# A change to a kernel

A Trainium2 kernel in Tile. Each change is traced through the code before it is run; then its result is given, and at the end why.

## The inputs

From the reference program:

~~~python
D_MODEL = 2048
BATCH = 1
SEQ = 256
DEPTH = 1
SSM_WIDTH = D_MODEL // 2
SSM_GROUP = 16
SSM_GROUPS = SSM_WIDTH // SSM_GROUP
SSM_STATE = 64
DT_MIN = 0.001
DT_MAX = 0.1
ATTN_HEADS = 8
HEAD_DIM = 128
ATTN_WIDTH = ATTN_HEADS * HEAD_DIM
MOBA_BLOCK = 256
MOBA_TOPK = 3
Q_BLOCK = 128
REL_BUCKETS = 32
REL_MAX_DIST = 128
D_FF = 4 * D_MODEL
N_MOD = 6
EPS = 1e-6
NEG_INF = -1e30
IN_WIDTH = SSM_WIDTH + 3 * ATTN_WIDTH + 2 * D_MODEL
kernel_name = "hybrid_s5_moba_gated_block"
_drawn_inputs = setup_inputs
def setup_inputs(seed: int = 0) -> dict:
    key = jax.random.key(seed)
    ks = jax.random.split(key, 24)
    f32 = jnp.float32
    nrm = lambda k, shape, s: jax.random.normal(k, shape, f32) * s
    n_idx = jnp.arange(SSM_STATE, dtype=f32)
    a_re = -0.5 + nrm(ks[4], (DEPTH, SSM_GROUPS, SSM_STATE), 0.01)
    a_im = math.pi * n_idx + nrm(ks[5], (DEPTH, SSM_GROUPS, SSM_STATE), 0.01)
    log_dt = jax.random.uniform(ks[6], (DEPTH, SSM_GROUPS), f32,
                                math.log(DT_MIN), math.log(DT_MAX))
    return {
        "x": nrm(ks[0], (BATCH, SEQ, D_MODEL), 1.0),
        "c": nrm(ks[1], (BATCH, D_MODEL), 1.0),
        "rel_bias": nrm(ks[2], (REL_BUCKETS, ATTN_HEADS), 0.5),
        "w_ada": nrm(ks[3], (DEPTH, D_MODEL, N_MOD * D_MODEL), 0.5 * D_MODEL ** -0.5),
        "b_ada": nrm(ks[7], (DEPTH, N_MOD * D_MODEL), 0.02),
        "norm_mix_g": 1.0 + nrm(ks[8], (DEPTH, D_MODEL), 0.02),
        "w_in": nrm(ks[9], (DEPTH, D_MODEL, IN_WIDTH), D_MODEL ** -0.5),
        "ssm_a_re": a_re,
        "ssm_a_im": a_im,
        "ssm_log_dt": log_dt,
        "ssm_b_re": nrm(ks[10], (DEPTH, SSM_GROUPS, SSM_STATE, SSM_GROUP), (2 * SSM_GROUP) ** -0.5),
        "ssm_b_im": nrm(ks[11], (DEPTH, SSM_GROUPS, SSM_STATE, SSM_GROUP), (2 * SSM_GROUP) ** -0.5),
        "ssm_c_re": nrm(ks[12], (DEPTH, SSM_GROUPS, SSM_GROUP, SSM_STATE), (2 * SSM_STATE) ** -0.5),
        "ssm_c_im": nrm(ks[13], (DEPTH, SSM_GROUPS, SSM_GROUP, SSM_STATE), (2 * SSM_STATE) ** -0.5),
        "ssm_d": nrm(ks[14], (DEPTH, SSM_WIDTH), 1.0),
        "w_glu": nrm(ks[15], (DEPTH, SSM_WIDTH, SSM_WIDTH), SSM_WIDTH ** -0.5),
        "b_glu": nrm(ks[16], (DEPTH, SSM_WIDTH), 0.02),
        "w_proj_ssm": nrm(ks[17], (DEPTH, SSM_WIDTH, D_MODEL), SSM_WIDTH ** -0.5),
        "w_proj_attn": nrm(ks[18], (DEPTH, ATTN_WIDTH, D_MODEL), ATTN_WIDTH ** -0.5),
        "w_out": nrm(ks[19], (DEPTH, D_MODEL, D_MODEL), D_MODEL ** -0.5),
        "norm_mlp_g": 1.0 + nrm(ks[20], (DEPTH, D_MODEL), 0.02),
        "w_ff1": nrm(ks[21], (DEPTH, D_MODEL, D_FF), D_MODEL ** -0.5),
        "w_ff2": nrm(ks[22], (DEPTH, D_FF, D_MODEL), D_FF ** -0.5),
        "norm_final_g": 1.0 + nrm(ks[23], (D_MODEL,), 0.02),
    }
def setup_inputs(seed=0):
    import zlib
    import numpy as np
    out = dict(_drawn_inputs(seed))
    spreads = {}
    factors = {'rel_bias': 3.412,
     'norm_mix_g': 8.0,
     'ssm_a_re': 64.0,
     'ssm_a_im': 64.0,
     'ssm_log_dt': 64.0,
     'ssm_b_re': 64.0,
     'ssm_b_im': 64.0,
     'ssm_c_re': 64.0,
     'ssm_c_im': 64.0,
     'w_glu': 2.732,
     'b_glu': 64.0,
     'norm_mlp_g': 6.184,
     'norm_final_g': 8.323}
    for name, (base, spread) in spreads.items():
        noise = np.random.default_rng([zlib.crc32(name.encode()), seed]).standard_normal(out[name].shape)
        drawn = base * np.exp(spread * noise) if base else spread * noise
        out[name] = __import__('jax').numpy.asarray(drawn.astype(out[name].dtype))
    for name, factor in factors.items():
        out[name] = (out[name] * factor).astype(out[name].dtype)
    return out
~~~

## The kernel

This version passes the check below. Parts that the changes do not touch are left out, as marked.

~~~python
import math
from contextlib import ExitStack, nullcontext
import numpy as np
import concourse.bacc as bacc
import concourse.bass as bass
import concourse.tile as tile
from concourse import mybir
from concourse.bass_utils import run_bass_kernel_spmd as _run
from concourse.masks import make_identity
F32 = mybir.dt.float32
F32R = mybir.dt.float32r
I32 = mybir.dt.int32
AF = mybir.ActivationFunctionType
OP = mybir.AluOpType
AX = mybir.AxisListType
P = 128
S = 256
D = 2048
KT = D // P
DFF = 8192
H = 8
EPS = 1e-6
NEG = -1e30
MAGIC = 12582912.0
LOG2E = 1.4426950408889634
LN2H = 0.693145751953125
LN2L = math.log(2.0) - LN2H
INV2PI = 1.0 / (2.0 * math.pi)
PI1 = 6.28125
PI2 = float(np.float32(np.round((2 * math.pi - PI1) * 2.0 ** 20) / 2.0 ** 20))
PI3 = 2 * math.pi - PI1 - PI2
SIN2PI = 2.0 * math.pi * (1.0 - 2.0 ** -21)
GELU_A = math.sqrt(0.044715)
GELU_B = math.sqrt(2.0 / math.pi)
VL = 383
OFF = 300
HOT = 4000
OF1 = 3000
SR1 = .3
SR2 = 1.4
SC = 1.0
NS = 2
SL = 6
R1 = 1.65
R2 = .95
R3 = .25
RS0 = .7
RS1 = .25
RS2 = .7
GR = (4, 6, 6)
PP = ((), (4,), (7,))
RAT = 1.5
RSS = .43
RPA = .75
RWO = .55
RM = .55
NP = 4
TW = 9
def _bucket_onehot():
    d = np.arange(256)
    nf = np.maximum(d, 1).astype(np.float32)
    large = 16 + (np.log(nf / np.float32(16)) / np.float32(math.log(8.0)) * np.float32(16)).astype(np.int32)
    b = np.where(d < 16, d, np.minimum(large, 31))
    oh = np.zeros((32, VL), np.float32)
    oh[b, 255 - d] = 1.0
    return oh
class Kern:
    def __init__(self, ctx, tc, a, out):
        self.tc, self.nc, self.a, self.out = tc, tc.nc, a, out
        e = ctx.enter_context
        self.cp = e(tc.tile_pool(name="cp", bufs=1))
        self.big = e(tc.tile_pool(name="big", bufs=1))
        self.wp = e(tc.tile_pool(name="wp", bufs=3))
        self.ps = e(tc.tile_pool(name="ps", bufs=1, space=bass.MemoryType.PSUM))
        self.dr = e(tc.tile_pool(name="dr", bufs=1, space=bass.MemoryType.DRAM))
        self.lanes = {}
        self.early = True
        self.last = self.gate = self.hgate = self.agate = None
        self.gates = []
        self.done = []
    def hot(self):
        return self.tc.high_priority(offset=HOT)
    def bank(self, name):
        return self.ps.tile([P, 512], F32, name=name, tag="mm", bufs=5)
    def aux(self, name):
        return self.ps.tile([P, 512], F32, name=name, tag="ax", bufs=3)
    def tmp(self, name):
        return self.bank(name) if self.early else self.aux(name)
    def slot(self, tag, shape, dt=F32, name=None):
        return self.big.tile(shape, dt, name=name or tag, tag=tag, bufs=1)
    def a2(self, name):
        self.ahl = self.slot("AHL", [P, KT, 2, S], F32R, name=name)
        self.ah, self.al = self.ahl[:, :, 0, :], self.ahl[:, :, 1, :]
    def after(self, ins=None):
        return self.tc.issue_after(ins.ins) if ins else nullcontext()
    def pin(self, ins):
        return self.tc.keep_in_program_order(ins)
    def lane(self, name, jobs, rate, credit=0.0):
        self.lanes[name] = [list(jobs), rate, credit]
    def step(self):
        for ln in self.lanes.values():
            ln[2] = min(ln[2] + ln[1], 3.0)
            while ln[0] and ln[2] >= 1.0:
                ln[2] -= 1.0
                ln[0].pop(0)()
    def flush(self, *names):
        for n in names or list(self.lanes):
            while self.lanes[n][0]:
                self.lanes[n][0].pop(0)()
    def load(self, src, kt, c0):
        w = self.wp.tile([P, 1024], F32, name="wraw", tag="wraw", bufs=7)
        self.last = self.nc.sync.dma_start(w, src[kt * P:(kt + 1) * P, c0:c0 + 1024])
        return w
    def split(self, hi, lo, src):
        with self.after(self.hgate):
            h = self.nc.scalar.copy(hi, src)
        with self.after(self.gate):
            s = self.nc.vector.tensor_sub(lo, src, hi.bitcast(F32))
        self.done.append((s, h))
        return s
    def stream(self, src, kts, c0, homes=None):
        for n, kt in enumerate(kts):
            with self.tc.high_priority(offset=OFF):
                w = self.load(src, kt, c0)
                if homes and n in homes:
                    hi, lo = homes[n]()
                else:
                    hi = self.wp.tile([P, 1024], F32R, name="whi", tag="whi", bufs=4)
                    lo = self.wp.tile([P, 1024], F32R, name="wlo", tag="wlo", bufs=4)
                self.gate, self.hgate = self.gates.pop(0) if self.gates else (None, None)
                self.split(hi, lo, w)
                self.gate = self.hgate = None
            yield kt, hi, lo
            self.step()
    def gemm_t(self, src, kts, c0, xh, xl, koff=0, mid=None):
        nc = self.nc
        banks = [self.bank(f"pt{b}") for b in range(4)]
        n = len(kts)
        for i, (kt, hi, lo) in enumerate(self.stream(src, kts, c0)):
            kx = kt - koff
            turn = None
            if isinstance(mid, dict):
                turn = mid[i]() if i in mid else None
            elif mid and i == n // 2:
                mid()
            for blk in range(8):
                o = banks[blk // 2][:, (blk % 2) * S:(blk % 2 + 1) * S]
                c = slice(blk * P, (blk + 1) * P)
                st, sp = i == 0 and blk % 2 == 0, i == n - 1
                with self.after(turn):
                    nc.tensor.matmul(o, hi[:, c], xh[:, kx, :], start=st, stop=False, skip_group_check=True)
                nc.tensor.matmul(o, hi[:, c], xl[:, kx, :], start=False, stop=False, skip_group_check=True)
                self.mm = nc.tensor.matmul(o, lo[:, c], xh[:, kx, :], start=False, stop=sp, skip_group_check=True)
        return banks
    def stream2(self, src, kts, c0):
        for k0 in kts[::2]:
            with self.tc.high_priority(offset=OFF):
                w = self.wp.tile([P, 1024], F32, name="wraw", tag="wraw", bufs=7)
                self.last = self.nc.sync.dma_start(
                    w.rearrange("p (k n) -> p k n", k=2),
                    src[k0 * P:(k0 + 2) * P, c0:c0 + 512].rearrange("(k p) n -> p k n", p=P))
                hi = self.wp.tile([P, 1024], F32R, name="whi", tag="whi", bufs=4)
                lo = self.wp.tile([P, 1024], F32R, name="wlo", tag="wlo", bufs=4)
                self.gate, self.hgate = self.gates.pop(0) if self.gates else (None, None)
                self.split(hi, lo, w)
                self.gate = self.hgate = None
            yield k0, hi, lo
            self.step()
    def gemm_w(self, src, kts, c0, x2):
        nc = self.nc
        banks = [self.bank(f"pw{b}") for b in range(4)]
        n = len(kts) // 2
        for i, (k0, hi, lo) in enumerate(self.stream2(src, kts, c0)):
            for b in range(4):
                for k in range(2):
                    c = slice(k * 512 + b * P, k * 512 + (b + 1) * P)
                    nc.tensor.matmul(banks[b], hi[:, c], x2[:, k0 + k].rearrange("p h s -> p (h s)"),
                                     start=i + k == 0, stop=False, skip_group_check=True)
                    self.mm = nc.tensor.matmul(banks[b][:, 0:S], lo[:, c], x2[:, k0 + k, 0, :], start=False,
                                               stop=i == n - 1 and k == 1, skip_group_check=True)
        return banks
    def homes(self, at, tags):
        st, out = {}, {}
        def pair(tag, j, n):
            if j == 0:
                st[tag] = self.slot(tag, [P, n, 2, 1024], F32R, name="w" + tag)
            return st[tag][:, j, 0], st[tag][:, j, 1]
        for tag in tags:
            n = {"VT": 2, "QT": 2, "AHL": 4}.get(tag, 1)
            for j in range(n):
                out[at] = lambda tag=tag, j=j, n=n: pair(tag, j, n)
                at += 1
        return out
    def gemm_h(self, src, kts, c0, xh, xl, homes, tail, side=3, turns=((), ())):
        nc = self.nc
        banks = [self.bank(f"pn{b}") for b in range(4)]
        n = len(kts)
        def dot(t, s, i, kt, hi, lo):
            at = [z for j, z in turns[t] if i >= j][-1:]
            o, tk, c = banks[t * 2 + s], slice(t * P, (t + 1) * P), slice(s * 512, (s + 1) * 512)
            with self.after(self.turned[at[0]] if at else last):
                nc.tensor.matmul(o, xh[:, kt, tk], hi[:, c], start=i == 0, stop=False)
            nc.tensor.matmul(o, xl[:, kt, tk], hi[:, c], start=False, stop=False)
            self.mm = nc.tensor.matmul(o, xh[:, kt, tk], lo[:, c], start=False, stop=i == n - 1)
        held, last = [], None
        for i, unit in enumerate(self.stream(src, kts, c0, homes)):
            for t in range(2):
                if t and i >= n - tail:
                    held.append((i,) + unit)
                    continue
                for s in range(2):
                    dot(t, s, i, *unit)
        last = self.mm
        yield banks
        for u in held[:tail - side]:
            for s in range(2):
                dot(1, s, *u)
        for s in range(2):
            for u in held[tail - side:]:
                dot(1, s, *u)
        yield banks
    def gemm_e(self, src, kts, c0, xh, xl, homes, koff):
        nc = self.nc
        n = len(kts)
        def dot(o, t, c, i, kt, hi, lo, last=None):
            tk, kx = slice(t * P, (t + 1) * P), kt - koff
            with self.after(last):
                nc.tensor.matmul(o, xh[:, kx, tk], hi[:, c], start=i == 0, stop=False)
            nc.tensor.matmul(o, xl[:, kx, tk], hi[:, c], start=False, stop=False)
            self.mm = nc.tensor.matmul(o, xh[:, kx, tk], lo[:, c], start=False, stop=i == n - 1)
        first = [(self.bank("pe0"), slice(0, 512)), (self.aux("pe1"), slice(512, 1024))]
        held = []
        for i, unit in enumerate(self.stream(src, kts, c0, homes)):
            held.append((i,) + unit)
            for o, c in first:
                dot(o, 0, c, *held[-1])
        last = self.mm
        yield first
        then = []
        for name, c in (("pe2", slice(0, 512)), ("pe3", slice(512, 768)), ("pe4", slice(768, 1024))):
            o = (self.aux(name) if name == "pe3" else self.bank(name))[:, 0:c.stop - c.start]
            for u in held:
                dot(o, 1, c, *u, last=last)
            then.append((o, c))
        yield then
    def gemm_n(self, src, kts, c0, xh, xl, koff=0, tail=1):
        nc = self.nc
        banks = [self.bank(f"pn{b}") for b in range(4)]
        n = len(kts)
        held, prev = [], None
        for i, unit in enumerate(self.stream(src, kts, c0)):
# ... lines 252 to 270 left out
    def ada_first(self, j, half, done):
# ... lines 272 to 275 left out
        def load(i):
            w = st[i] = self.wp.tile([P, 1024], F32, name="wraw", tag="wraw", bufs=7)
            with self.after(self.last):
                ld = nc.sync.dma_start(w, self.a["wan"][j, half, i])
            if self.early:
                self.last = ld
# ... lines 282 to 297 left out
        def spread():
            pc = self.tmp("adac")
            with self.after(None if half < 2 else self.mm):
                for k in range(2):
                    self.adac = nc.tensor.matmul(pc[:, k:k + 1], st["acc"][:, k * P:(k + 1) * P],
                                                 (self.ones if half < 2 else self.one)[:, 0:1], start=True, stop=True)
            done(pc[:, 0:2])
        units = [(lambda i=i: load(i), lambda i=i: total(i)) for i in range(4)]
        return units if half < 2 else units + [(lambda: None, spread)]
    def ada_job(self, vec, k0, n, done):
        nc, v = self.nc, self.nc.vector
        pc = self.cp.tile([P, 2 * n], F32, name="pc", tag=f"pc{n}", bufs=3)
        st = {}
        def load(i):
            w = st[i] = self.wp.tile([P, 1024], F32, name="wraw", tag="wraw", bufs=7)
            r0 = vec * D + (k0 + i // 2) * P
            with self.after(self.last):
                ld = nc.sync.dma_start(w, self.a["wat"][r0:r0 + P, (i % 2) * 1024:(i % 2 + 1) * 1024])
            if self.early:
                self.last = ld
        def total(i):
            w = st.pop(i)
            with self.after(self.agate or (None if self.early else self.done[-1][0])):
                v.scalar_tensor_tensor(w, w, 1.0, self.cb[:, (i % 2) * 1024:(i % 2 + 1) * 1024], op0=OP.mult,
                                       op1=OP.mult, accum_out=pc[:, i:i + 1])
            if i == 2 * n - 1:
                s = self.cp.tile([P, n], F32, name="pcs", tag=f"pcs{n}", bufs=2)
                v.tensor_add(s, pc[:, 0::2], pc[:, 1::2])
                done(s)
        return [(lambda i=i: load(i), lambda i=i: total(i)) for i in range(2 * n)]
    def ahead(self, units):
        def job(i):
            if i < len(units):
                units[i][0]()
            if i:
                units[i - 1][1]()
        return [lambda i=i: job(i) for i in range(len(units) + 1)]
    def ada_bcast(self, cols, dst, gate=None):
        p = self.aux("adab")
        for i in range(4):
            with self.after(gate):
                self.nc.tensor.transpose(p[:, i * P:(i + 1) * P], cols[:, i:i + 1].to_broadcast([P, P]), self.ident)
        self.nc.scalar.copy(dst, p)
    def col(self, name, n):
        return self.cp.tile([P, n], F32, name=name, tag=name)
# ... lines 343 to 363 left out
    def rows(self):
        nc, a = self.nc, self.a
        self.cols = self.col("cols", 136)
        nc.gpsimd.dma_start(self.cols, a["cols"])
        self.gmix = self.cols[:, 0:16]
        self.gmlp = self.cols[:, 16:32]
        self.bglu = self.cols[:, 32:40]
        self.bada = [self.cols[:, 40 + 16 * i:56 + 16 * i] for i in range(6)]
    def load_x(self):
        self.x = self.slot("X16", [P, 2, D], name="x")
        def piece(t, c):
            with self.after(None if self.early else self.last):
                self.nc.sync.dma_start(self.x[:, t, c], self.a["x"][0, t * P:(t + 1) * P, c])
        return [lambda t=t, c=c: piece(t, slice(c, c + 1024)) for c in (0, 1024) for t in range(2)]
    def rstd(self, ss, n, name):
        nc = self.nc
        v = self.cp.tile([P, n], F32, name=name + "v", tag=name + "v")
        s = self.cp.tile([P, n], F32, name=name + "s", tag=name + "s")
        t = self.cp.tile([P, n], F32, name=name + "t", tag=name + "t")
        nc.vector.tensor_scalar(v, ss, 1.0 / D, EPS, op0=OP.mult, op1=OP.add)
        self.sq_last = nc.scalar.activation(s, v, AF.Sqrt)
        nc.vector.reciprocal(s, s)
        nc.vector.scalar_tensor_tensor(t, s, -0.5, s, op0=OP.mult, op1=OP.mult)
        nc.vector.tensor_mul(t, t, v)
        self.rs_last = nc.vector.scalar_tensor_tensor(s, t, 1.5, s, op0=OP.add, op1=OP.mult)
        return s
# ... lines 390 to 406 left out
    def make_h1(self, kts, A, B):
        nc, v = self.nc, self.nc.vector
        for ks in self.pairs(kts):
            o = slice(ks[0], ks[-1] + 1)
            x = self.x[:, o, :]
            with self.after(None if self.early else self.done[-1][0]):
                v.tensor_mul(x, x, self.R[:, None, :].to_broadcast([P, 2, S]))
            h = self.big.tile([P, 2, S], F32, name="htmp", tag="htmp", bufs=1)
            for k, kt in enumerate(ks):
                nc.scalar.activation(h[:, k, :], self.x[:, kt, :], AF.Identity, scale=A[:, kt:kt + 1],
                                     bias=B[:, kt:kt + 1])
            self.split(self.ah[:, o, :], self.al[:, o, :], h)
    def bias_prep(self):
# ... lines 420 to 422 left out
        rb = self.cp.tile([32, H], F32, name="rb", tag="rb")
# ... lines 424 to 431 left out
        self.scr = self.dr.tile([P, VL], F32, name="scr")
        nc.gpsimd.dma_start(self.scr, vec)
    def bias_load(self):
        self.tz = self.slot("S5", [P, H, S], name="tz")
        s = self.scr
        for g in range(8):
            src = bass.AP(tensor=s.tensor, offset=s.offset + 127 - 16 * g, ap=[[H * VL - 1, 16], [VL, H], [1, S]])
            self.nc.gpsimd.dma_start(self.tz[16 * g:16 * g + 16], src)
# ... lines 440 to 460 left out
    def ssm_params(self):
# ... lines 462 to 497 left out
        AB = self.col("AB", 128)
        A = AB.rearrange("p (c k j) -> p c k j", c=2, k=2)
# ... lines 500 to 528 left out
    def ssm_load(self):
        self.spar = self.s4[:, 0:96]
        self.nc.gpsimd.dma_start(self.spar, self.a["spar"][:, 0:96])
        self.d2 = self.col("d2", 32)
        self.nc.gpsimd.dma_start(self.d2, self.a["spar"][:, 96:128])
    def ssm_load_bc(self):
        self.cmp = self.slot("S5", [P, 4, 32, 16], name="cmp")
        self.ct = self.rt0[:, 0:1024].rearrange("p (i j c) -> p i j c", i=2, c=16)
        with self.after(self.last):
            self.nc.sync.dma_start(self.cmp[:, 0:2], self.a["bt"])
        with self.after(self.last):
            self.nc.sync.dma_start(self.ct, self.a["ct"])
    def ssm_cc(self):
        self.cc = self.slot("QT", [P, 2, 32, 4, 16], name="cc")
        for i in range(2):
            self.nc.scalar.activation(self.cc[:, i, :, 0, :], self.ct[:, i], AF.Copy, scale=1.0 - 2.0 * i)
# ... lines 545 to 559 left out
    def parts(self, build, part):
        ops = []
        def job(i):
            if i == 0:
                ops.extend(build(part))
            with self.after(self.done[-1][0]):
                for op in ops[2 * i:2 * i + 2]:
                    op()
        return [lambda i=i: job(i) for i in range(3)]
# ... lines 569 to 582 left out
    def ssm_build2(self, i, b):
        nc = self.nc
        self.VT = self.bp.rearrange("p i j s c -> p i j (s c)")
        p = self.aux("trv")
        for k in range(8):
            for h in range(2):
                q = slice(64 * h, 64 * h + 64)
                nc.tensor.matmul(p[q, k * 64:(k + 1) * 64], self.VT[q, i, 8 * b + k, :], self.ident[q, q],
                                 start=True, stop=True)
        nc.scalar.copy(self.VT[:, i, 8 * b:8 * b + 8, :], p.rearrange("q (k n) -> q k n", n=64))
    def ssm_build3(self, part):
        c = self.cc
        A1, A2 = [(self.Are[:, k], self.Aim[:, k]) for k in range(2)]
        if part == 0:
            return self.cmul(c[:, 0, :, 1], c[:, 1, :, 1], *A1, c[:, 0, :, 0], c[:, 1, :, 0], neg=True)
        else:
            return self.cmul(c[:, 0, :, 2:4], c[:, 1, :, 2:4], *A2, c[:, 0, :, 0:2], c[:, 1, :, 0:2], neg=True)
    def ssm_build4(self):
        nc, v = self.nc, self.nc.vector
        def diag():
            self.RT = self.slot("RT", [P, 32, 64], name="rt")
            v.tensor_mul(self.RT, self.id2[:, None, :].to_broadcast([P, 32, 64]),
                         self.d2[:, :, None].to_broadcast([P, 32, 64]))
        def spread(b):
            nr = self.tt[:, b % 2].rearrange("p (i j s c) -> p i j s c", i=2, s=4, c=16)
            for i in range(2):
                nc.scalar.copy(nr[:, i], self.cmp[:, 2 + i, 8 * b:8 * b + 8, None, :].to_broadcast([P, 8, 4, 16]))
# ... lines 610 to 624 left out
        def first():
            diag()
            spread(0)
        def rest(b):
            if b < 3:
                spread(b + 1)
            block(b)
        return [first] + [lambda b=b: rest(b) for b in range(4)]
    def ssm_builds(self):
        return ([self.ssm_load_bc] + [lambda: None] * 2 + [self.ssm_cc]
                + sum([self.parts(self.ssm_build1, i) for i in range(4)], [])
                + sum([self.parts(self.ssm_build3, i) for i in (0, 1)], [])
                + [lambda i=i, b=b: self.ssm_build2(i, b) for i in range(2) for b in range(4)] + self.ssm_build4())
    def pairs(self, kts):
        return [kts[i:i + 2] for i in range(0, len(kts), 2)]
    def make_h_t(self, x, kts):
        for ks in self.pairs(kts):
            p = self.tmp("trh")
            for k, kt in enumerate(ks):
                for t in range(2):
                    self.nc.tensor.transpose(p[:, k * S + t * P:k * S + (t + 1) * P],
                                             x[:, t, kt * P:(kt + 1) * P], self.ident)
            yield p
    def make_h(self, x, kts, A, B, pre=None):
        nc = self.nc
        self.h_lo = []
        pre = iter(pre or self.make_h_t(x, kts))
        for ks in self.pairs(kts):
            p = next(pre)
            h = self.big.tile([P, 2, S], F32, name="htmp", tag="htmp", bufs=1)
            for k, kt in enumerate(ks):
                nc.scalar.activation(h[:, k, :], p[:, k * S:(k + 1) * S], AF.Identity,
                                     scale=A[:, kt:kt + 1], bias=B[:, kt:kt + 1])
            o = slice(ks[0], ks[-1] + 1)
            self.h_lo.append(self.split(self.ah[:, o, :], self.al[:, o, :], h[:, 0:len(ks), :]))
    def attn1(self, h):
# ... lines 661 to 669 left out
        st = self.cp.tile([P, 6], F32, name="ast", tag="ast", bufs=2)
# ... lines 671 to 677 left out
    def attn2(self, h):
        nc = self.nc
        s, pT = self.asc[:, h % 2, 0:384], self.asc[:, h % 2, 384:768]
        p2 = self.aux("ptr")
        for i in range(3):
            nc.tensor.transpose(p2[:, i * P:(i + 1) * P], s[:, i * P:(i + 1) * P], self.ident)
        nc.scalar.copy(pT, p2[:, 0:384])
    def attn3(self, h):
        nc = self.nc
        pT = self.asc[:, h % 2, 384:768]
        p3 = self.aux("pav")
        hs = slice(h * P, (h + 1) * P)
        nc.tensor.matmul(p3[:, 0:S], self.v[:, 0, hs], pT[:, 0:S], start=True, stop=True)
        nc.tensor.matmul(p3[:, P:S], self.v[:, 1, hs], pT[:, S:384], start=False, stop=True,
                         skip_group_check=True)
        nc.scalar.copy(self.yatt[:, h, :], p3[:, 0:S])
    def attn_jobs(self):
        def job(*fs):
            def run():
                for f, h in fs:
                    f(h)
            return run
        jobs = [job((self.attn1, 0)), job((self.attn1, 1))]
        for h in range(H):
            jobs.append(job((self.attn2, h)))
            jobs.append(job((self.attn3, h), (self.attn1, h + 2)) if h + 2 < H else job((self.attn3, h)))
        return jobs
    def hop(self, out, q):
        for j4 in range(4):
            for s in range(4):
                for h in range(2):
                    u = self.U2[64 * h + 16 * s:64 * h + 16 * s + 16, j4, :]
                    y = (self.yT if out else self.uT)[32 * j4 + 16 * h:32 * j4 + 16 * h + 16, s]
                    y = y.rearrange("p k c -> p (k c)")
                    q.dma_start(*((y, u) if out else (u, y)))
    def hop_in(self):
        self.U2 = self.slot("S4", [P, 4, 512], name="u2")
        self.hop(False, self.nc.gpsimd)
    def hop_out(self):
        self.yT = self.slot("S3", [P, 4, 8, 64], name="yT")
        self.hop(True, self.nc.gpsimd)
    def ssm_start(self):
        self.rw = self.slot("SV", [P, 4, 512], name="rw")
        self.sri = self.slot("S5", [P, 2, 2, 512], name="sri")
        self.nc.vector.memset(self.sri.rearrange("p e i (j c) -> p (e i j) c", c=64)[:, :, 0:1], 0.0)
    def ssm_table(self, b):
        nc, v = self.nc, self.nc.vector
        if b == 0:
            self.tbl = self.slot("S3", [P, 2, 2, 512], name="tbl")
        cs, sn = self.tbl[:, b % 2, 0], self.tbl[:, b % 2, 1]
        v.tensor_mul(sn.rearrange("p (k c) -> p k c", c=64), self.cvec[:, None, :].to_broadcast([P, 8, 64]),
                     self.g[:, b::4, None].to_broadcast([P, 8, 64]))
        nc.scalar.activation(cs, sn, AF.Identity, bias=self.mpos)
        nc.scalar.activation(cs, cs, AF.Identity, bias=self.mneg)
        v.tensor_sub(cs, sn, cs)
    def ssm_trig(self, b):
        nc = self.nc
        cs, sn = self.tbl[:, b % 2, 0], self.tbl[:, b % 2, 1]
        nc.scalar.activation(sn, cs, AF.Sin, scale=SIN2PI)
        nc.scalar.activation(cs, cs, AF.Abs)
        nc.scalar.activation(cs, cs, AF.Sin, scale=-2.0 * math.pi, bias=self.hpi)
# ... lines 739 to 741 left out
        pr, pi = self.aux("vr"), self.aux("vi")
        for i, p in ((0, pr), (1, pi)):
            for k in range(8):
                c = slice(k * 64, (k + 1) * 64)
                for h in range(2):
                    q = slice(64 * h, 64 * h + 64)
                    nc.tensor.matmul(p[q, c], self.VT[q, i, 4 * k + b, :], self.U2[q, b, c], start=True, stop=True)
        wr, wi, t1, dk = [self.rw[:, i] for i in range(4)]
        v.tensor_mul(dk.rearrange("p (k c) -> p k c", c=64), self.cone[:, None, :].to_broadcast([P, 8, 64]),
                     self.mag4[:, b::4, None].to_broadcast([P, 8, 64]))
        v.tensor_mul(wr, pr, cs)
        v.tensor_mul(wi, pr, sn)
        v.tensor_mul(t1, pi, sn)
        v.tensor_add(wr, wr, t1)
        v.tensor_mul(t1, pi, cs)
        v.tensor_sub(wi, t1, wi)
    def ssm_scan(self, b):
        v = self.nc.vector
        cs, sn = self.cur
        wr, wi, t1, dk = [self.rw[:, i] for i in range(4)]
        sr, si = self.sri[:, b % 2, 0], self.sri[:, b % 2, 1]
        for w in (wr, wi):
            v.tensor_tensor_scan(w, dk, w, 0.0, op0=OP.mult, op1=OP.add)
        f = lambda z: z.rearrange("p (j c) -> p j c", c=64)
        lo = lambda z: f(z)[:, :, 0:63]
        hi = lambda z: f(z)[:, :, 1:64]
        v.tensor_mul(hi(sr), lo(wr), lo(cs))
        v.tensor_mul(lo(t1), lo(wi), lo(sn))
        v.tensor_sub(hi(sr), hi(sr), lo(t1))
        v.tensor_mul(hi(si), lo(wr), lo(sn))
        v.tensor_mul(lo(t1), lo(wi), lo(cs))
        v.tensor_add(hi(si), hi(si), lo(t1))
    def ssm_ys(self, b):
        nc = self.nc
        p = self.aux("ys")
        for k in range(8):
            c = slice(k * 64, (k + 1) * 64)
            j = 4 * k + b
            for i in range(3):
                for h in range(2):
                    q = slice(64 * h, 64 * h + 64)
                    if i < 2:
                        nc.tensor.matmul(p[q, c], self.cc[q, i, j].rearrange("p s c -> p (s c)"),
                                         self.sri[q, b % 2, i, c], start=i == 0, stop=False)
                    else:
                        nc.tensor.matmul(p[q, c], self.RT[q, j, :], self.U2[q, b, c], start=False, stop=True)
        nc.scalar.copy(self.U2[:, b, :], p)
    def ssm_gelu(self):
        nc, v = self.nc, self.nc.vector
        for h in range(4):
            y = self.U2[:, h, :]
            t = self.big.tile([P, 512], F32, name="gt", tag="htmp", bufs=1)
            with self.after(self.done[-1][1]):
                nc.scalar.activation(t, y, AF.Square, scale=GELU_A)
            v.scalar_tensor_tensor(t, t, 1.0, y, op0=OP.add, op1=OP.mult)
            nc.scalar.activation(t, t, AF.Tanh, scale=GELU_B)
            nc.scalar.activation(t, t, AF.Identity, scale=0.5, bias=self.half)
            v.tensor_mul(y, t, y)
    def body(self):
        nc, a, v = self.nc, self.a, self.nc.vector
        with self.hot():
            self.s4 = self.slot("S4", [P, 2048], name="s4")
            self.tz0 = self.slot("T", [P, 2048], name="tz0")
            rc = self.tz0[:, 1408:1424]
            nc.sync.dma_start(rc, a["ccol"])
            self.ones = self.s4[:, 128:256]
            v.memset(self.ones, 1.0)
            self.eps = self.col("epsc", 1)
            v.memset(self.eps, EPS)
            nc.scalar.activation(self.col("dum0", 1), self.eps, AF.Silu)
            x = self.x = self.slot("X16", [P, KT, S], name="xt")
            for i in range(4):
                nc.sync.dma_start(x[:, 4 * i:4 * i + 4, :], a["xt"][:, 4 * i:4 * i + 4, :])
            self.cz = self.tz0[:, 1536:2048].rearrange("p (k m) -> p k m", k=KT)
            nc.gpsimd.memset(self.cz, 0.0)
            nc.scalar.activation(rc, rc, AF.Silu)
            v.tensor_copy(self.cz[:, :, 0], rc)
            self.rt0 = self.slot("RT", [P, 2048], name="rt0")
            self.cz2 = self.rt0[:, 1024:1536].rearrange("p (k m) -> p k m", k=KT)
            self.one = self.col("one", 1)
            v.memset(self.one, 1.0)
            nc.gpsimd.tensor_copy(self.cz2, self.cz)
            self.ident = self.col("ident", P)
            make_identity(nc, self.ident)
            self.rows()
            self.ssm_load()
        self.consts()
        A1, B1 = self.col("A1", KT), self.col("B1", KT)
        A2, B2 = self.col("A2", KT), self.col("B2", KT)
        def fin_scale(vec, A, g, k0, n):
            s = slice(k0, k0 + n)
            def f(acc):
                v.tensor_add(A[:, s], acc, self.bada[vec][:, s])
                v.scalar_tensor_tensor(A[:, s], A[:, s], 1.0, g()[:, s], op0=OP.add, op1=OP.mult)
            return f
        def fin_shift(vec, B, k0, n):
            s = slice(k0, k0 + n)
            return lambda acc: v.tensor_add(B[:, s], acc, self.bada[vec][:, s])
        def mod1(k0, n):
            return (self.ada_job(1, k0, n, fin_scale(1, A1, lambda: self.gmix, k0, n))
                    + self.ada_job(0, k0, n, fin_shift(0, B1, k0, n)))
        def mod2(ch):
            return (self.ada_job(4, 4 * ch, 4, fin_scale(4, A2, lambda: self.gmlp, 4 * ch, 4))
                    + self.ada_job(3, 4 * ch, 4, fin_shift(3, B2, 4 * ch, 4)))
        groups = []
        for n in GR:
            groups.append((sum(GR[:len(groups)]), n))
        def modn(half):
            return (self.ada_first(1, half, fin_scale(1, A1, lambda: self.gmix, 2 * half, 2))
                    + self.ada_first(0, half, fin_shift(0, B1, 2 * half, 2)))
        def modp(q, k0):
            return (self.ada_first(1, q, fin_scale(1, A1, lambda: self.gmix, k0, 2))
                    + self.ada_first(0, q, fin_shift(0, B1, k0, 2)))
        first = modn(0)
        def run(i, j):
            for ld, tot in first[i:j]:
                ld()
                tot()
        win = a["w_in"][0]
        nf = len(first)
        with self.tc.high_priority(offset=OF1):
            self.norm1()
            self.a2("ah")
            run(0, nf)
            self.make_h1(range(0, 2), A1, B1)
            self.gates = [(None, None)] + [(None, self.done[-1][1])] * 2
            self.cb = self.col("cb", D)
            for i in range(4):
                self.ada_bcast(rc[:, 4 * i:4 * i + 4], self.cb[:, 512 * i:512 * i + 512], self.adac)
            self.ssm_params()
            self.bias_prep()
        rest = modn(1)
        def second(i):
            with self.tc.high_priority(offset=OF1):
                for ld, tot in rest[4 * i:4 * i + 4]:
                    ld()
                    tot()
                if i == 0:
                    return self.adap
                self.make_h1(range(2, 4), A1, B1)
                self.gates = self.done[-1:]
        self.early = False
        self.qk = self.slot("S1", [P, 2, 8, S], name="qk")
        self.v = self.slot("SV", [P, 2, 1024], name="v")
        self.uT = self.slot("S3", [P, 4, 8, 64], name="uT")
        def qk_evac(i, banks, add):
            for b in range(4):
                d = self.qk[:, i, 2 * b:2 * b + 2, :]
                src = banks[b].rearrange("p (k s) -> p k s", s=S)
                if add:
                    v.tensor_add(d, d, src)
                else:
                    nc.scalar.copy(d, src)
        def v_evac(banks, add):
            for b in range(4):
                d = self.v[:, b // 2, (b % 2) * 512:(b % 2 + 1) * 512]
                if add:
                    v.tensor_add(d, d, banks[b])
                else:
                    nc.scalar.copy(d, banks[b])
        def u_evac(banks, add):
            for b in range(4):
                d = self.uT[:, :, 2 * b:2 * b + 2, :]
                src = banks[b].rearrange("p (k c s) -> p s k c", k=2, s=4)
                if add:
                    v.tensor_add(d, d, src)
                else:
                    nc.scalar.copy(d, src)
        gpart = {}
        def g_evac(banks, add):
            if add:
                self.ga = self.slot("X16", [P, KT, S], name="ga")
            else:
                gpart["p"] = self.slot("S4", [P, 8, S], name="gp")
            for b in range(4):
                s = slice(2 * b, 2 * b + 2)
                src = banks[b].rearrange("p (k s) -> p k s", s=S)
                if add:
                    v.tensor_add(self.ga[:, s, :], gpart["p"][:, s, :], src)
                else:
                    nc.scalar.copy(gpart["p"][:, s, :], src)
        g1t = {}
        def gcol(vec, ch, acc):
            s = self.cp.tile([P, 4], F32, name="gc", tag=f"gc{ch}", bufs=1)
            v.tensor_add(s, acc, self.bada[vec][:, 4 * ch:4 * ch + 4])
            return s
        def fin_g1(ch):
            def f(acc):
                g1t[ch] = gcol(2, ch, acc)
            return f
        def g1_row(ch):
            while ch not in g1t:
                self.lanes["ada"][0].pop(0)()
            if ch == 0:
                g1t["t"] = self.slot("S4", [P, D], name="g1b")
            self.ada_bcast(g1t[ch], g1t["t"][:, ch * 512:(ch + 1) * 512])
        late = self.ahead(mod2(0) + mod2(1) + sum([self.ada_job(2, 4 * ch, 4, fin_g1(ch)) for ch in range(4)], [])
                          + mod2(2) + mod2(3))
        def qkvu(which, g0, g1):
            kts = range(groups[g0][0], sum(groups[g1]))
            mid = {1: lambda: second(0), 2: lambda: second(1)} if (which, g0) == (0, 0) else (lambda: need(g1)) if g1 > g0 else None
            need(g0)
            if which < 2:
                qk_evac(which, self.gemm_t(win, kts, 1024 + 1024 * which, self.ah, self.al, mid=mid), g0)
            elif which == 2:
                v_evac(self.gemm_n(win, kts, 3072, self.ah, self.al), g0)
            elif which == 4:
                g_evac(self.gemm_t(win, kts, 4096, self.ah, self.al, mid=mid), g0)
            else:
                u_evac(self.gemm_t(win, kts, 0, self.ah, self.al), g0)
        ready = []
        def hjob(k0):
            def f():
                self.make_h1(range(k0, k0 + 2), A1, B1)
                ready.append(k0)
            return f
        def need(g):
            while 2 * len(ready) < sum(GR[1:g + 1]):
                self.lanes["ada"][0].pop(0)()
            if g:
                self.lanes["ada"][1] = R2 if g < len(GR) - 1 else R3
            if g == len(GR) - 1:
                self.lanes["ssm"][1] = SR2
        chain = [lambda: None] * 3
        for g in range(1, len(GR)):
            k0, n = groups[g]
            rows = mod1(k0, n - 2 * len(PP[g]))
            cols = sum([modp(2 + sum(PP, ()).index(q), 2 * q) for q in PP[g]], [])
            units = [u for _, _, u in sorted([((i + .5) / len(z), m, u) for m, z in enumerate((rows, cols))
                                              for i, u in enumerate(z)], key=lambda e: e[:2])]
            chain += self.ahead(units) + [hjob(k0 + i) for i in range(0, n, 2)]
        self.lane("ada", chain + late, R1)
        self.lane("ssm", [lambda: None] * SL + self.ssm_builds(), SR1, SC)
        for u in ((0, 0, 0), (1, 0, 0), (2, 0, 0), (3, 0, 0), (4, 0, 1), (3, 1, 1), (2, 1, 1), (1, 1, 1), (0, 1, 2),
                  (4, 2, 2), (3, 2, 2)):
            qkvu(*u)
        self.flush("ssm")
        self.bias_load()
        self.hop_in()
        self.lane("tab", [lambda: None] * 4 + [lambda: self.ssm_table(0), lambda: self.ssm_table(1),
                                               lambda: self.ssm_trig(0), lambda: self.ssm_trig(1)], 0.7)
        qkvu(1, 2, 2)
        qkvu(2, 2, 2)
        self.flush("tab")
        ga = self.ga
        self.asc = ga[:, 8:14, :].rearrange("p k s -> p (k s)").rearrange("p (i n) -> p i n", i=2)
        self.yatt = self.slot("T", [P, 8, S], name="yatt")
        gb = self.slot("S1", [P, KT, S], name="gb")
        def scan(b):
            self.ssm_scan(b)
        def table(b):
            self.ssm_table(b)
            self.ssm_trig(b)
        bgl = []
        for b in range(4):
            bgl += [lambda b=b: self.ssm_in(b), lambda b=b: scan(b)]
            if b:
                bgl.append(lambda b=b: self.ssm_ys(b - 1))
            if b < 2:
                bgl.append(lambda b=b: table(b + 2))
        bgl.append(lambda: self.ssm_ys(3))
        bgl.append(self.ssm_gelu)
        bgl.append(self.hop_out)
        self.lane("m", self.attn_jobs() + [self.ssm_start], RAT, 1.0)
        self.lanes["ada"][1] = RS0
        def to_ssm():
            self.flush("m")
            self.lane("m", bgl, RSS)
            self.lanes["ada"][1] = RS1
        for i in range(1, 4):
            if i == 3:
                self.lanes["ada"][1] = RS2
            dst, c0 = ((ga, 4096), (ga, 5120), (gb, 6144), (gb, 7168))[i]
            banks = self.gemm_t(win, range(KT), c0, self.ah, self.al, mid=to_ssm if i == 1 else None)
            for b in range(4):
                nc.scalar.copy(dst[:, (i % 2) * 8 + 2 * b:(i % 2) * 8 + 2 * b + 2, :],
                               banks[b].rearrange("p (k s) -> p k s", s=S))
        self.flush("m")
        self.lanes["ada"][1] = RPA
        def sig(t, q):
            d = t[:, 4 * q:4 * q + 4, :].rearrange("p k s -> p (k s)")
            with self.after(self.done[-1][1]):
                nc.scalar.activation(d, d, AF.Sigmoid)
        self.lane("sig", [lambda t=t, q=q: sig(t, q) for t in (gb, ga) for q in range(4)], 1.0)
        yh = self.slot("SV", [P, 8, S], F32R, name="yh")
        yl = self.slot("S5", [P, 8, S], F32R, name="yl")
        for k in range(4):
            self.split(yh[:, 2 * k:2 * k + 2], yl[:, 2 * k:2 * k + 2], self.yatt[:, 2 * k:2 * k + 2])
        def proj_attn(cg):
            banks = self.gemm_t(a["w_proj_attn"][0], range(8), cg * 1024, yh, yl)
            for b in range(4):
                d = gb[:, cg * 8 + 2 * b:cg * 8 + 2 * b + 2, :].rearrange("p k s -> p (k s)")
                v.tensor_mul(d, d, banks[b])
        proj_attn(0)
        yy = self.slot("VT", [P, 2, 8, S], F32R, name="yy")
        yT = self.yT.rearrange("p s k c -> p k s c")
        sc4 = lambda z: z.rearrange("p k (s c) -> p k s c", s=4)
        self.gate, self.hgate = self.done[-4]
        for k in range(4):
            self.split(sc4(yy[:, 0, 2 * k:2 * k + 2]), sc4(yy[:, 1, 2 * k:2 * k + 2]), yT[:, 2 * k:2 * k + 2])
        self.gate = self.hgate = None
        banks = self.gemm_t(a["w_glu"][0], range(8), 0, yy[:, 0], yy[:, 1])
        gg = self.slot("QT", [P, 2, 8, S], F32R, name="gg")
        sg = self.slot("T", [P, 4, 2, S], name="sg")
        for b in range(4):
            t = sg[:, b]
            for k in range(2):
                nc.scalar.activation(t[:, k], banks[b][:, k * S:(k + 1) * S], AF.Sigmoid,
                                     bias=self.bglu[:, 2 * b + k:2 * b + k + 1])
            s = slice(2 * b, 2 * b + 2)
            v.tensor_mul(sc4(t), sc4(t), yT[:, s])
            self.split(gg[:, 0, s], gg[:, 1, s], t)
        proj_attn(1)
        self.a2("mh")
        mh, ml = self.ah, self.al
        for cg in range(2):
            banks = self.gemm_t(a["w_proj_ssm"][0], range(8), cg * 1024, gg[:, 0], gg[:, 1])
            for b in range(4):
                s = slice(cg * 8 + 2 * b, cg * 8 + 2 * b + 2)
                d = ga[:, s, :]
                dk = d.rearrange("p k (c s) -> p k s c", s=4)
                v.tensor_mul(dk, dk, banks[b].rearrange("p (k s c) -> p k s c", k=2, s=4))
                v.tensor_add(d, d, gb[:, s, :])
                self.split(mh[:, s], ml[:, s], d)
        self.lane("x", self.load_x(), .25, -.5)
        self.lane("g1", [lambda ch=ch: g1_row(ch) for ch in range(4)], .25)
        self.lanes["ada"][1] = RWO
        x1 = self.x
        xs = self.slot("S1", [P, 2, D], name="xs")
        sq = self.col("sq", 8)
        for cg in range(2):
            if cg:
                self.pin(nc.scalar.activation(self.col("dum1", 1), self.eps, AF.Sqrt))
            if cg:
                parts = self.gemm_h(a["w_out"][0], range(KT), cg * 1024, mh, ml, self.homes(
                    KT - TW, ("VT", "QT", "T", "SV", "S3", "RT", "S5")), TW,
                                    turns=((), ((KT - 3, 1),)))
                banks = next(parts)
            else:
                banks = self.gemm_n(a["w_out"][0], range(KT), cg * 1024, mh, ml)
            self.flush("x", "g1")
            def add1(t):
                with self.hot():
                    for b in (2 * t, 2 * t + 1):
                        c = slice(cg * 1024 + (b % 2) * 512, cg * 1024 + (b % 2) * 512 + 512)
                        tmp = xs[:, t, c]
                        self.pin(v.tensor_mul(tmp, banks[b], g1t["t"][:, c]))
                        self.pin(v.tensor_add(x1[:, t, c], x1[:, t, c], tmp))
                        self.square = nc.scalar.activation(tmp, x1[:, t, c], AF.Square,
                                             accum_out=sq[:, t * 4 + cg * 2 + b % 2:t * 4 + cg * 2 + b % 2 + 1])
            if cg == 0:
                add1(0)
                add1(1)
        rs2, self.turned = {}, {}
        def scale2(c, t):
            o, i_ = xs[:, t, c * 512:(c + 1) * 512], x1[:, t, c * 512:(c + 1) * 512]
            return v.tensor_scalar(o, i_, rs2[t], None, op0=OP.mult)
        scaled, roots = {}, {}
        def norm2(t, turn):
            add1(t)
            turn()
            with self.hot():
                ss = self.col(f"ss2{t}", 1)
                self.pin(v.reduce_sum(ss, sq[:, 4 * t:4 * t + 4], axis=AX.X))
                rs2[t] = self.rstd(ss, 1, f"r2{t}")
                roots[t] = self.sq_last
                scaled[t] = [scale2(c, t) for c in range(2)][0]
                trh = []
                for c in range(2):
                    trh.append(self.tmp("trh"))
                    for k in range(4):
                        kt = 4 * c + k
                        self.turned[2 * t + c] = nc.tensor.transpose(
                            trh[c][:, k * P:(k + 1) * P], xs[:, t, kt * P:(kt + 1) * P], self.ident)
            def piece(c):
                tk = slice(t * P, (t + 1) * P)
                with self.hot():
                    h = self.big.tile([P, 4, P], F32, name="htmp", tag="htmp", bufs=1)
                    for k in range(4):
                        kt = 4 * c + k
                        nc.scalar.activation(h[:, k], trh[c][:, k * P:(k + 1) * P], AF.Identity,
                                             scale=A2[:, kt:kt + 1], bias=B2[:, kt:kt + 1])
                    self.split(mh[:, 4 * c:4 * c + 4, tk], ml[:, 4 * c:4 * c + 4, tk], h)
                return self.done[-1]
            return piece
        piece0 = norm2(0, lambda: None)
        h00 = piece0(0)
        next(parts)
        h01 = []
        piece1 = norm2(1, lambda: h01.append(piece0(1)))
        h01 = h01[0]
        piece1(0)
        h1 = piece1(1)[0]
        self.gates = [(None, None)] + [(scaled[0], None)] * 2 + [(scaled[0], roots[0])] * 2 + [(h01[0], h00[1])]
        self.gates += [(scaled[1], self.square), (scaled[1], roots[1])]
        g2b = self.slot("S3", [P, D], name="g2b")
        def fin_g2(ch):
            return lambda acc: self.ada_bcast(gcol(5, ch, acc), g2b[:, ch * 512:(ch + 1) * 512])
        late2 = self.ahead(sum([self.ada_job(5, 4 * ch, 4, fin_g2(ch)) for ch in range(4)], []))
        w1, w2 = a["w_ff1"][0], a["w_ff2"][0]
        ffs = {}
# ... lines 1143 to 1188 left out
        def last2(t, o, c, q, keep=None):
            keep = keep or (lambda ins: ins)
            d = acc[:, t, c]
            with self.hot():
                keep(v.tensor_mul(d, o, g2b[:, c]))
                keep(v.tensor_add(x1[:, t, c], x1[:, t, c], d))
                nc.scalar.activation(d, x1[:, t, c], AF.Square, accum_out=fq[:, q:q + 1])
# ... lines 1196 to 1270 left out
_INS = ["x", "rel_bias", "w_in", "w_glu", "w_proj_ssm", "w_proj_attn", "w_out", "w_ff1", "w_ff2", "norm_final_g"]
def _layouts(i):
# ... lines 1273 to 1280 left out
    return {"xt": f("x").T.reshape(KT, P, S).transpose(1, 0, 2), "wat": f("w_ada").T,
            "cols": np.concatenate(cols).T, "spar": np.concatenate(spar).T,
            "ccol": f("c").reshape(KT, P).T,
            "wan": np.stack([f("w_ada")[:, j * D:(j + 1) * D].reshape(4, 4, P, 8, 256).transpose(3, 0, 2, 1, 4)
                             [[0, 1, *sum(PP, ())]].reshape(-1, 4, P, 1024) for j in (0, 1)]),
            "bt": np.stack(b, 1), "ct": np.stack(c, 1)}
def kernel(**inputs):
# ... lines 1288 to 1292 left out
    for name, arr in host.items():
        arrays[f"in_{name}_dram"] = arr
        aps[name] = nc.dram_tensor(f"in_{name}_dram", arr.shape, mybir.dt.from_np(arr.dtype),
                                   kind="ExternalInput").ap()
    out = nc.dram_tensor("out_0_dram", (1, S, D), F32, kind="ExternalOutput").ap()
# ... lines 1298 to 1302 left out
~~~

## The check

Each version is built for the chip and then run in the instruction-level simulator with its race detector on. The run must end, and the outputs must be finite and agree with the reference within bounds. A version can fail by a data race, a semaphore race, a deadlock, NaN or inf, wrong values, a read of memory that it has not written, or a refusal by the build. The simulator fills memory that was never written with NaN and refuses most reads of bytes that still belong to an earlier tile. Tile gives a tile its slot at its first write; tiles of one tag take their slots in the order in which the code first writes them, while other ready work may be reordered; a deadlock over slots is found when the kernel is built. The race detector takes semaphore waits and drains, with what follows from them, as order. Queue order serves between TensorE's matmuls and transposes, except in the row-tile case below; on another engine it does not order a compute instruction's write after an earlier compute instruction's read, whatever the distance. It also counts as data races, when nothing orders them, two engines on one PSUM bank and 32-partition quadrant, reads included; two matmuls from different row tiles of one tiling mode into one bank and quadrant; and two Pool instructions in which different Q7 cores both read or both write the same 16 partitions, the cores being counted from each operand's start partition. A wait on an engine's compute instruction covers its earlier compute instructions. Most reads of SBUF or PSUM bytes last written under another tensor's name are refused, padding included.

## Change 1, to the kernel above

~~~diff
--- before.py
+++ after.py
@@ -48,7 +48,7 @@
 RS1 = .25
 RS2 = .7
 GR = (4, 6, 6)
-PP = ((), (4,), (7,))
+PP = ((), (3, 4), ())
 RAT = 1.5
 RSS = .43
 RPA = .75
~~~

### Trace

1. The diff has one hunk: `PP = ((), (4,), (7,))` becomes `((), (3, 4), ())`. `GR` stays (4, 6, 6). The change touches the host array `wan`, the `modp` indices, the n passed to `mod1`, the tags `pc{n}`/`pcs{n}`, and the number of jobs in `chain` on lane "ada". No PSUM tag or semaphore is named.

2. Does the host array still match? `[[0, 1, *sum(PP, ())]]` picks [0, 1, 3, 4], again four blocks. `modp(2 + sum(PP, ()).index(q), 2 * q)` gives (2, 6) and (3, 8). Block q of 256 columns covers k-tiles 2q and 2q+1, so the blocks hold tiles 6–7 and 8–9, as the destinations ask.

3. Is every column of A1 and B1 produced? Group 1 is (4, 6): `mod1(4, 2)` covers 4–5 and the columns cover 6–9. Group 2 is (10, 6): `mod1(10, 6)` covers 10–15, and its last weight row block is tile 15, inside its vec section. Coverage is complete.

4. New tags: pc2, pcs2, pc6, pcs6. The tiles are [P, 4], [P, 2], [P, 12], [P, 6]; at 32-byte padding that is 96 + 64 + 192 + 64 = 416 bytes per partition. The total cannot be formed, since `consts`, `norm1` and others are left out; the growth is small. In `total`, pc is written through `accum_out` for all i up to 2n-1 before `pc[:, 0::2]` is read.

5. Do the two column sets collide? `cols` concatenates them and the sort keeps each list's order, so each `spread` is traced before the next set's first `total`. The accumulator lines of `ada_first` are left out; the printed `load` does not touch `acc`.

6. When do the h pieces appear? `chain` starts with 3 empty jobs, then `self.ahead(units)`, then the hjobs. Before: rows 16 + columns 10 = 26 units, 27 jobs, so hjob(4) is job 31, hjob(6) job 32, hjob(8) job 33. After: rows 2·4 = 8, columns 4·5 = 20 (`units + [(lambda: None, spread)]`), so 28 units, 29 jobs, and hjob(4) is job 33.

7. Who waits for those jobs? `qkvu(4, 0, 1)` calls `need(0)`, whose loop condition is 0 < 0, so nothing is popped. Its kts are range(0, 10), and `mid` is `need(1)`, run only at `elif mid and i == n // 2`, i = 5. Tile kt = 4 is consumed at i = 4, before that call. Only the lane's pace can have written `ah[:, 4]` by then.

8. Pace: the four earlier calls `(0..3, 0, 0)` each run 4 stream units, 16 steps. In the fifth call, four more steps precede the body at i = 4, since `self.step()` follows each yield. That is 20 steps at R1 = 1.65, nominally exactly 33 jobs.

9. Does the 33rd run at step 20? Credits go 1.65, 2.30, 1.95, 2.60 and so on, never above 2.60, so the cap of 3.0 never bites. The double 1.65 is below the real number by 0.4·2^-52 and its last mantissa digit is 6, even, so sums in [2, 4) are exact. After twenty steps the shortfall is 8·2^-52: the credit is just under 2.0, and `while ... ln[2] >= 1.0` runs one job, not two. The count is 32. The middle trips agree: step 10 has 2.50 and 16 jobs done.

10. Thus at i = 4 the last job run is the final `ahead` job; hjob(4) waits for step 21, after the body at kt = 4. The earlier kernel had jobs 31 and 32 done here, then `need(1)` at i = 5 popped the third.

11. Is tile 4 written elsewhere? Before this only `make_h1(range(0, 2))` and `make_h1(range(2, 4))` write `ah`/`al`. So `nc.tensor.matmul(o, hi[:, c], xh[:, kx, :], ...)` with kx = 4 reads bytes of tile "ah" that nothing wrote. Tile derives dependencies from traced accesses, so the later hjob write becomes a write after this read and cannot supply it.

12. Group 2 starts later: `need(2)` for `(0, 1, 2)` comes at its i = 6, kt = 10, in time (range(4, 16), n // 2 = 6). The defect is confined to kt = 4.

13. Ranking: the unwritten read of `ah[:, 4]` and `al[:, 4]` is certain on every schedule, as it is fixed by tracing. The bytes are NaN filler or an earlier tile's remains; NaN in the gate banks would be its consequence. The forecast is a read of unwritten memory.

Verdict before the run: it reads memory that it has not written, or goes out of bounds (chance of passing: 4 in 100).

### Result

The version read memory that it had not written, or went out of bounds.

~~~text
RuntimeError: Attempt to read data for sbuf tensor ah_149 (id: 30) accessed memory that's uninitialized
~~~

## Trying a fix

Steps 10 and 11 found this fault: `ah_149` is tile "ah", read uninitialized at kt = 4 with 32 jobs run. The repair must trace `hjob(4)` before that body. The midpoint trigger is the slip, so `need(g1)` moves to the group's first tile in both spanning calls.

~~~diff
--- before.py
+++ after.py
@@ -940,5 +940,5 @@
         def qkvu(which, g0, g1):
             kts = range(groups[g0][0], sum(groups[g1]))
-            mid = {1: lambda: second(0), 2: lambda: second(1)} if (which, g0) == (0, 0) else (lambda: need(g1)) if g1 > g0 else None
+            mid = {1: lambda: second(0), 2: lambda: second(1)} if (which, g0) == (0, 0) else {groups[g1][0] - groups[g0][0]: lambda: need(g1)} if g1 > g0 else None
             need(g0)
             if which < 2:
~~~

`need(1)` now runs at i = 4 before the body and traces the three h pieces; `need` returns None, so `after(turn)` adds nothing. For (0, 1, 2) the key stays 6. Thirty steps at 0.95 plus a credit near 1 cover group 2's 28 jobs. Space is unchanged. Remaining risk lies in the left-out `ada_first` lines, now run for two column sets in one group, and in the shifted schedule. Chance of passing: 86 in 100.

The patched version passed the check.

The run confirms that `need(1)` at i = 4 puts the writer before the read; it was not run on a chip. It cures the fault at any rate and keeps all of `PP`. It gives up some pacing: three h pieces are traced together, and `R2` starts one step earlier. "in both spanning calls" is false: for (0, 1, 2) the key stays 6. The forecast's thirty steps rest partly on `gemm_n`'s left-out lines.

## Why change 1 failed

The deciding rule is Tile's, which takes dependencies from the traced accesses: a read traced before its writer cannot depend on it. Before the change these lines were protected only by pace, `hjob(4)` being job 31 of the 32 run by then; the forced drain stood after the first read in that version too. A chip would be harmed too, since the matmul would use whatever bytes lie there.

The trace in hindsight. The forecast was right, by the right cause. Steps 6 to 9 decided it, and the recount agrees.

Step 10 is false in "then `need(1)` at i = 5 popped the third": step 21 comes before that call, lifts the credit to just under 2.65 and runs two jobs, so in the earlier kernel job 33, `hjob(8)`, was already done and `need(1)` popped nothing. Step 9's "never above 2.60" holds for the twenty steps counted only.

Step 8 took four steps from `gemm_n`, partly left out; step 5 left the accumulator lines of `ada_first` open, and the patched version, which runs two column sets in one group, passed. The message settles step 13's doubt: uninitialized bytes, not an earlier tile's remains.

To carry over. When a change alters a job list that is drained at a rate, or that rate, recount which job number writes each tile and how many jobs have run at its first read, floating-point rounding included, and check that a forced drain stands before that first read and not after it.
